# A change to a kernel

A Trainium2 kernel in raw Bass. Each change is traced through the code before it is run; then its result is given, and at the end why.

## The inputs

From the reference program:

~~~python
D_MODEL = 1024
BATCH = 1
SEQ = 1024
DEPTH = 1
N_MLSTM_HEADS = 4
MLSTM_WIDTH = D_MODEL // 2
V_HEAD_DIM = MLSTM_WIDTH // N_MLSTM_HEADS
QK_HEAD_DIM = V_HEAD_DIM // 2
QK_WIDTH = N_MLSTM_HEADS * QK_HEAD_DIM
N_GATES = 4 * N_MLSTM_HEADS
CHUNK = 128
N_FOURIER_GROUPS = 4
FOURIER_WIDTH = D_MODEL - MLSTM_WIDTH
FOURIER_GROUP_DIM = FOURIER_WIDTH // N_FOURIER_GROUPS
MIX_WIDTH = MLSTM_WIDTH + FOURIER_WIDTH
IN_SPLITS = [QK_WIDTH, QK_WIDTH, MLSTM_WIDTH, MLSTM_WIDTH, FOURIER_WIDTH, N_GATES]
IN_COLS = sum(IN_SPLITS)
D_FF = 4 * D_MODEL
N_MOD = 6
ALPHA = (2 * DEPTH) ** 0.25
BETA = (8 * DEPTH) ** -0.25
LN_EPS = 1e-5
_first_inputs = first_inputs
_narrow_inputs = first_inputs
DEPTH_2 = 2
N_HEADS = 8
QK_NOPE = 128
QK_ROPE = 64
V_HEAD = 128
Q_LORA = 384
KV_LORA = 256
ATTN_WIDTH = N_HEADS * V_HEAD
ROPE_THETA = 10000.0
Q_BLOCK = 128
CONV_WIDTH = D_MODEL
CONV_K = 31
RMS_EPS = 1e-6
N_MIXERS = 2
N_MLA = (DEPTH_2 + 1) // 2
N_CONV = DEPTH_2 // 2
HEAD_DIM = 64
def setup_inputs(seed=0):
    out = dict(first_inputs(seed))
    for name, value in second_inputs(seed + 1).items():
        if name != "x":
            out[name + "_2"] = value
    for name, value in third_inputs(seed + 2).items():
        if name != "x":
            out[name + "_3"] = value
    return out
def setup_inputs(seed=0):
    import zlib
    import numpy as np
    out = dict(_drawn_inputs(seed))
    spreads = {}
    factors = {}
    for name, (base, spread) in spreads.items():
        noise = np.random.default_rng([zlib.crc32(name.encode()), seed]).standard_normal(out[name].shape)
        drawn = base * np.exp(spread * noise) if base else spread * noise
        out[name] = __import__('jax').numpy.asarray(drawn.astype(out[name].dtype))
    for name, factor in factors.items():
        out[name] = (out[name] * factor).astype(out[name].dtype)
    return out
~~~

## The kernel

This version passes the check below. Parts that the changes do not touch are left out, as marked.

~~~python
from contextlib import ExitStack
import concourse.bass as bass
from concourse import mybir
F32 = mybir.dt.float32
I32 = mybir.dt.int32
ALU = mybir.AluOpType
ACT = mybir.ActivationFunctionType
AX = mybir.AxisListType
P = 128
SEQ = 1024
D = 1024
NT = SEQ // P
DT = D // P
HALF = 512
# ... lines 15 to 19 left out
    def __init__(self, sem, names, rounds=1, base=0):
        self.sem, self.names, self.rounds, self.turn, self.base = sem, names.split(), rounds, 0, base
    def did(self, name):
        assert self.names[self.turn % len(self.names)] == name, (name, self.names, self.turn)
        self.turn += 1
        return self.sem, 1
    def after(self, i, name):
        return self.sem, self.base + i * len(self.names) + (self.names.index(name) + 1)
    def lead(self):
        return self.sem, len(self.names)
    def all(self, lead=0):
        return self.sem, self.base + (self.rounds + lead) * len(self.names)
# ... lines 32 to 41 left out
STREAM[2] = [("mla_in", 14, 8), ("mla_heads", 8, 10), ("mla_out", 8, 8), ("conv_in", 24, 8), ("conv_out", 8, 8)]
# ... lines 43 to 49 stand in the diff
              ("conv_b_in", 24), ("conv_dw_w", 248), ("conv_dw_b", 8), ("conv_ln_g", 8), ("conv_ln_b", 8),
# ... lines 51 to 60 left out
def build(nc, io, out):
    with ExitStack() as ctx:
        def sb(name, shape, dt=F32):
            return ctx.enter_context(nc.sbuf_tensor(name, shape, dt))
        def sem(name):
            return ctx.enter_context(nc.semaphore(name))
        X = sb("X", [P, DT, SEQ])
        H = sb("H", [P, DT, SEQ])
        ABC = sb("ABC", [P, 3 * DT, SEQ])
        A, B, C = ABC[:, 0:DT, :], ABC[:, DT:2 * DT, :], ABC[:, 2 * DT:3 * DT, :]
        Af, Bf, Cf, Hf = (t[:, :, :].rearrange("p m t -> p (m t)") for t in (A, B, C, H))
        ring = sb("ring", [P, RING, SLOT])
        params = sb("params", [P, N_PARAMS])
        kept = sb("kept", [P, 2048])
        ident = sb("ident", [P, P])
# ... lines 76 to 80 left out
        cols = sb("cols", [P, 896])
        small = sb("small", [P, 96])
        bank = ctx.enter_context(nc.psum_tensor("bank", [P, 8, HALF], F32))
        def par(name, m=0, n=1):
            return params[:, PARAM_AT[name] + m:PARAM_AT[name] + m + n]
        eps_ln = par("eps", 0)
        eps_rms = par("eps", 1)
# ... lines 88 to 94 left out
        def steps(tag, names, rounds=1):
            return Steps(sem(tag), names, rounds)
# ... lines 97 to 159 left out
        def half_of(t, m, h):
            return t[:, m, h * HALF:(h + 1) * HALF]
# ... lines 162 to 172 left out
        def in_sequence(kind, names, rounds=1):
# ... lines 174 to 203 left out
                rows = lambda j, *tiles: [f"{what}{k}_{j}" for k in tiles for what in ("scaled", "formed")]
# ... lines 205 to 415 left out
                    self.std = norm_steps(slot, "std", "msq0 mean0 0 msq1 mean1 1" if centred else "0 1")
# ... lines 417 to 426 left out
                    self.std = norm_steps(slot, "std", "0 1")
                    self.spread = norm_steps(slot, "spread", "0 1")
# ... lines 429 to 437 left out
            def all(self):
                return self.done.all() if self.affine else self.out.all()
        def norm_square(act, N, m, h, src, ready, scale=1.0):
# ... lines 441 to 531 left out
        def norm_affine(act, N, j, k, dst, gain, bias, func=ACT.Identity):
# ... lines 533 to 551 left out
            def did(self, what, j):
                return self.dve.did(f"{what}_{j}")
            def after(self, j, what):
                return self.dve.after(0, f"{what}_{j}")
# ... lines 556 to 573 left out
        def seven_product(S, j, slot, lhs, rhs, start=True):
# ... lines 575 to 578 left out
        def seven_products(pe, S, j, rhs, free, ready={}, beside=None):
# ... lines 580 to 616 left out
        if 1 in BLOCKS:
# ... lines 618 to 633 left out
            in_centred, in_scaled, in_ready = (steps(f"in_{what}", " ".join(f"{j}_{k}" for j, k in IN_ORDER))
                                               for what in ("centred", "scaled", "ready"))
            rstd_rows = A[:, 4, :]
# ... lines 637 to 642 stand in the diff
            channel_dft = steps("channel_dft", "low0 low1 high0 high1 low2 high2 low3 high3 middle")
            channel_taken_v = steps("channel_taken_vector", "low0 low1 high0 high1 middle")
# ... lines 645 to 651 stand in the diff
            cell_zero = steps("cell_zero", "zeroed")
            CELLS = 2 * NT
# ... lines 654 to 658 left out
            cell_dve = steps("cell_vector", in_turn(("masked", "queries", "values", "probs"), ("neg", "guard", "den", "recip", "state")))
# ... lines 660 to 680 left out
            spread = B[:, 2:4, :]
# ... lines 682 to 689 left out
            hid_restored = sem("hid_restored")
            t3_up, t2_up, t4_up = (fours(X[:, n:n + 2, :]) for n in (0, 2, 4))
            t3_down, t2_down, t4_down = (fours(B[:, n:n + 2, :]) for n in (0, 2, 4))
            down_part = B[:, 7, :].rearrange("p (n t) -> p n t", n=2)
            def last_summed(m, h):
# ... lines 695 to 701 stand in the diff
            folded_in = [kept[:, 2 * P + g * HALF:2 * P + (g + 1) * HALF] if g < 2 else folded[:, g, :] for g in range(4)]
# ... lines 703 to 705 left out
            R = 64
            RC = 36
            row = lambda k: Cf[0:R, k * SEQ:(k + 1) * SEQ]
# ... lines 709 to 716 stand in the diff
            ends = small[0:R, 8:48].rearrange("p (k c) -> p k c", k=5)
            decays = small[:, 48:80].rearrange("p (n c) -> p n c", n=4)
            recips = small[:, 80:96].rearrange("p (k h) -> p k h", k=4)
            at = 0
# ... lines 721 to 724 left out
            weights_t = [carve(512) for _ in range(2)]
            probs_t = [norm_room[:, 512 * n:512 * n + 512] for n in range(2)]
            values = [carve(516, "p (h v) -> p h v", h=4) for _ in range(2)]
            queries = [carve(256, "p (q t) -> p q t", q=2) for _ in range(2)]
            keys_tok = [carve(256, "p (h k) -> p h k", h=4) for _ in range(2)]
# ... lines 730 to 745 left out
        def b1_sync(sp):
# ... lines 747 to 768 left out
                        ada(n)
            for name in ["dft", "mix"] + [f"{w}{g}" for g in range(FF_GROUPS) for w in ("up", "down")]:
                stream(sp, name)
        def b1_gpsimd(pool):
            pool.dma_start(gate_w, io["gate_w"]).then_inc(gates_landed, 16)
            pool.dma_start(chan_dft, io["chan_dft"]).then_inc(fourier_landed, 16)
            S = seven_proj
            pool.wait_ge(*in_ready.all())
# ... lines 777 to 782 left out
            nc.gpsimd.tensor_tensor(t4_proj, quarter(H, 1, 0), t2_proj, ALU.subtract).then_inc(*rhs_proj.did("t4"))
# ... lines 784 to 789 stand in the diff
            pool.dma_start(X[:, :, :], io["x"]).then_inc(x_again, 16)
            pool.wait_ge(*channel_dft.all())
            pool.dma_start(kept[:, 0:14 * P], io["lstm_const"]).then_inc(lstm_landed, 16)
            pool.wait_ge(*rows_pe.after(0, "em"))
            pool.wait_ge(*rows_act.after(0, "r_em"))
            pool.wait_ge(*rows_dve.after(0, "dec"))
# ... lines 796 to 861 left out
        def b1_tensor(pe):
# ... lines 863 to 905 left out
            for first in (0, 4):
                for h in range(2):
# ... lines 908 to 913 left out
                    for k in range(first, first + 4):
# ... lines 915 to 918 left out
                        for m in range(2):
                            mm = nc.tensor.matmul(bank[:, 2 * m + h, :], ring[:, m, k * P:(k + 1) * P], half_of(H, k, h),
                                                  start=(k == 0), stop=(k == DT - 1), skip_group_check=True)
# ... lines 922 to 937 stand in the diff
            pe.wait_ge(*seven_proj.after(5, "c21"))
            pe.wait_ge(*seven_proj.act.all())
            for s, b in ((0, 0), (1, 0), (0, 1), (1, 1), (2, 0), (2, 1), (3, 0), (3, 1)):
# ... lines 941 to 946 left out
                    for g in (2 * b, 2 * b + 1):
                        at = (g % 2) * 256
# ... lines 949 to 967 left out
            for g in range(4):
# ... lines 969 to 977 left out
                for s in range(4):
                    mm = nc.tensor.matmul(odd[:, 0:1], spectra[:, s, g, 0:P], par("alternate"), start=False, stop=(s == 3),
                                          skip_group_check=True)
# ... lines 981 to 984 left out
# ... lines 985 to 991 stand in the diff
            pe.wait_ge(*rows_dve.all())
            pe.wait_ge(*cell_zero.all())
# ... lines 994 to 1007 stand in the diff
                for h in range(4):
                    mm = nc.tensor.transpose(bank[:, 7, h * P:(h + 1) * P], A[:, 4 + h, now], ident[:, :])
                mm.then_inc(*cell_pe.did(f"values{n}"))
                if n:
                    pe.wait_ge(*cell_dve.after(0, f"probs{n - 1}"))
                for h in range(4):
                    rows = half_rows(h)
                    mm = nc.tensor.matmul(bank[:, 2 + h % 2, h // 2 * P:(h // 2 + 1) * P], A[rows, 2 + h // 2, now], A[rows, h // 2, now],
                                          start=True, stop=True, skip_group_check=True)
# ... lines 1017 to 1023 stand in the diff
                pe.wait_ge(*cell_dve.after(0, f"probs{n}"))
                if n:
                    pe.wait_ge(*cell_act.after(0, f"out{n - 1}"))
                if n >= 2:
                    pe.wait_ge(*cell_dve.after(0, f"state{n - 2}"))
# ... lines 1029 to 1113 left out
        def b1_scalar(act):
# ... lines 1115 to 1133 left out
            for j, k in IN_ORDER:
# ... lines 1135 to 1141 left out
                nc.scalar.activation(half_of(H, k, j), half_of(H, k, j), ACT.Identity, scale=mod[:, 8 + k:9 + k], bias=mod[:, k:k + 1]
                                     ).then_inc(*in_ready.did(f"{j}_{k}"))
# ... lines 1144 to 1153 stand in the diff
                    n = 2 * (j - 3) + m
                    nc.scalar.activation(B[:, n, :], B[:, n, :], ACT.Sigmoid).then_inc(*out_gates.did(f"g{n}"))
            for j in range(7):
# ... lines 1157 to 1159 left out
                nc.scalar.activation(v_part[:, j % 2, :], seven_proj.bank(j, 0), ACT.Identity).then_inc(*seven_proj.act.did("p1"))
                if j in (4, 5):
# ... lines 1162 to 1168 stand in the diff
                    act.wait_ge(*rows_act.after(0, "exp"))
                    nc.scalar.activation(r_t, r_t, ACT.Ln, bias=1.0).then_inc(*rows_act.did("ln"))
            act.wait_ge(*rows_dve.after(0, "wi"))
            nc.scalar.activation(r_wi, r_wi, ACT.Exp).then_inc(*rows_act.did("r_wi"))
            act.wait_ge(*rows_dve.after(0, "wk"))
            nc.scalar.activation(r_wk, r_wk, ACT.Exp).then_inc(*rows_act.did("r_wk"))
# ... lines 1175 to 1180 stand in the diff
                    nc.scalar.activation(spectra[:, s, 2 * b:2 * b + 2, :], bank[:, 2 * (s % 2) + b, :],
# ... lines 1182 to 1185 left out
            act.wait_ge(*rows_dve.all())
            act.wait_ge(*cell_zero.all())
            def head_norm(c):
                n = at_ripe[c]
                for h in range(4):
                    last = nc.scalar.activation(sums[:, 0, c, h * P:(h + 1) * P], sums[:, 0, c, h * P:(h + 1) * P], ACT.Identity,
                                                scale=head_rstd[:, n, h:h + 1], bias=head_bias[:, n, h:h + 1])
                last.then_inc(*head_act.did(f"norm{c}"))
            for n in range(-1, CELLS):
                if n + 1 < CELLS:
                    i, d, c, now = cell_of(n + 1)
                    col = lambda k, h: token_cols[:, k, c, 32 * d + h:32 * d + h + 1]
                    act.wait_ge(*cell_dve.after(0, f"masked{n + 1}"))
                    rows = weights_t[(n + 1) % 2]
                    for h in range(4):
                        last = nc.scalar.activation(rows[:, h * P:(h + 1) * P], rows[:, h * P:(h + 1) * P], ACT.Exp, bias=col(0, h))
# ... lines 1202 to 1208 stand in the diff
                    i, d, c, now = cell_of(n)
                    act.wait_ge(*cell_dve.after(0, f"recip{n}"))
# ... lines 1211 to 1215 left out
            nc.scalar.activation(head_std[:, 0:4], head_mv[:, 0:4, :, 1], ACT.Sqrt, bias=eps_ln).then_inc(*head_act.did("std_early"))
# ... lines 1217 to 1263 left out
        def b1_vector(v):
# ... lines 1265 to 1302 left out
            def rows_reset():
                v.wait_ge(*ada_dve.all())
                nc.vector.memset(r_r, 1.0).then_inc(*rows_dve.did("reset1"))
                v.wait_ge(*rows_dve.after(0, "reset1"))
                nc.vector.memset(starts[0:4, :, 0:1], 0.0)
# ... lines 1308 to 1313 stand in the diff
                nc.vector.memset(ends, 0.0)
                nc.vector.memset(r_b, 0.0)
                nc.vector.memset(r_m, 0.0).then_inc(*rows_dve.did("zero"))
                v.wait_ge(*rows_dve.after(0, "zero"))
            def rows_sum(rows, turn, name):
                nc.vector.tensor_tensor_scan(r_b[rows, ::turn], r_r[rows, ::turn], r_f[rows, ::turn], 0.0, ALU.mult, ALU.add
                                             ).then_inc(*rows_dve.did(name))
            def rows_max(rows, turn, name):
                nc.vector.tensor_tensor_scan(r_m[rows, ::turn], r_f[rows, ::turn], r_i[rows, ::turn], 0.0, ALU.add, ALU.max
                                             ).then_inc(*rows_dve.did(name))
# ... lines 1324 to 1338 left out
                nc.vector.tensor_tensor(ends[:, 4, :], ends[:, 0, :], ends[:, 1, :], ALU.subtract).then_inc(*rows_dve.did("last"))
# ... lines 1340 to 1446 left out
            def head_recip(name, first, last, std):
                v.wait_ge(*head_act.after(0, std))
                nc.vector.reciprocal(head_rstd[:, first:last], head_std[:, first:last]).then_inc(*head_cols_ready.did(f"r_{name}"))
# ... lines 1450 to 1452 left out
            for n in range(-1, CELLS):
                if n + 1 < CELLS:
# ... lines 1455 to 1463 stand in the diff
                        v.wait_ge(*cell_pe.after(0, f"state{m - 2}"))
                    nc.vector.tensor_copy(values[m % 2][:, :, 0:P], bank[:, 7, :].rearrange("p (h v) -> p h v", h=4)
                                          ).then_inc(*cell_dve.did(f"values{m}"))
                    v.wait_ge(*cell_pe.after(0, f"scores{m}"))
                    v.wait_ge(*cell_act.after(0, f"weights{m}"))
                    nc.vector.tensor_tensor(by_side(probs_t[m % 2]), bank[:, 2:4, 0:256].rearrange("p e (q t) -> p e q t", q=2),
                                            by_side(weights_t[m % 2]), ALU.mult).then_inc(*cell_dve.did(f"probs{m}"))
                if n >= 0:
                    i, d, c, now = cell_of(n)
# ... lines 1473 to 2257 left out
        if 3 in BLOCKS:
# ... lines 2259 to 2305 left out
            head_sum = kept[:, 0:8 * P].rearrange("p (m r) -> p m r", m=8)
            head_spread = kept[:, 8 * P:16 * P].rearrange("p (m r) -> p m r", m=8)
            row_min = lambda n, e, part: cols[:, 8 * part + 2 * (n % 4) + e:8 * part + 2 * (n % 4) + e + 1]
# ... lines 2309 to 2314 stand in the diff
            shift_zero = steps("shift_zero", "zeroed")
# ... lines 2316 to 2325 stand in the diff
            y_ = r_
            a_, b_, g_ = B[:, 4:8, :], C[:, 0:4, :], C[:, 4:8, :]
# ... lines 2328 to 2334 stand in the diff
            pair_spread = kept[:, 4 * P:8 * P].rearrange("p (m r) -> p m r", m=4)
            pair_ones = kept[:, 8 * P:9 * P]
            decay_last = cols[:, 16:80].rearrange("p (m c) -> p m c", m=4)
            lnx_sum = norm_room[:, 0:4 * P].rearrange("p (m r) -> p m r", m=4)
            lnx_spread = norm_room[:, 4 * P:8 * P].rearrange("p (m r) -> p m r", m=4)
            lnx_ones = norm_room[:, 8 * P:9 * P]
            lnx_squares, rows_std, rows_recip = H[:, 0:4, :], H[:, 4, :], H[:, 5, :]
# ... lines 2342 to 2523 left out
        def b3_tensor(pe):
            def qk_sums():
# ... lines 2526 to 2545 stand in the diff
                            (10, 0, 0): lambda: qk_spread(4, 5), (11, 0, 0): lambda: qk_spread(6, 7)})
# ... lines 2547 to 2563 left out
            def values_turned(pair, half, b):
                for n in range(4):
                    at = (4 * half + n) * P
# ... lines 2567 to 2663 left out
            linear(pe, "lora3", lambda k: B[:, 5, :], 8, 12)
# ... lines 2665 to 2681 stand in the diff
                    pe.wait_ge(*(prep_act.after(0, f"sum{m - 2}") if m >= 2 else prep_dve.after(0, f"kk{m + 2}")))
# ... lines 2683 to 2685 left out
                    mm.then_inc(*prep_pe.did(f"bonus{m}"))
# ... lines 2687 to 2812 left out
            def head_sums(h):
                for m in range(4):
# ... lines 2815 to 2822 stand in the diff
                mix_rows(m, 0, 0)
# ... lines 2824 to 2827 left out
            for h in range(2):
                for m in range(4):
                    n = 4 * h + m
                    if n == 3:
                        pe.wait_ge(*lnx_act.after(0, "std1"))
# ... lines 2833 to 2840 stand in the diff
            linear(pe, "mix3", lambda k: C[:, k, :], 2,
# ... lines 2842 to 2844 left out
            for m, h in order(0, 2):
# ... lines 2846 to 2848 left out
                for k in range(DT):
# ... lines 2850 to 2855 left out
                    mm = nc.tensor.matmul(bank[:, 2 * m + h, :], ring[:, s % RING, k * P:(k + 1) * P],
                                          H[:, k, h * HALF:(h + 1) * HALF], start=(k == 0), stop=(k == DT - 1),
                                          skip_group_check=True)
# ... lines 2859 to 2918 left out
        def b3_scalar(act):
            def squares(m, h):
                if m < DT:
                    act.wait_ge(*took("qkv3", m, h))
                    nc.scalar.activation(half_of(C, m, h), half_of(A, m, h), ACT.Square).then_inc(*qk_act.did(f"{m}_{h}"))
# ... lines 2924 to 2930 stand in the diff
                act.wait_ge(*dil_pe.after(0, f"vturn{pair}_{half}"))
# ... lines 2932 to 2939 left out
            def out_kept(n):
                pair, b = UNITS[n]
                now = slice(b * P, (b + 1) * P)
# ... lines 2943 to 3007 left out
            for n, h in order(4, 14):
                raw_copy(n, h)
                if (n, h) == (4, 0):
                    act.wait_ge(*prep_dve.after(0, "scan3"))
                    nc.scalar.activation(decay_from, cum, ACT.Exp, scale=0.6065306597126334).then_inc(*prep_act.did("from"))
                    act.wait_ge(*prep_act.after(0, "from"))
                if (n, h) == (5, 0):
                    nc.scalar.activation(decay_to, cum, ACT.Exp, scale=-0.6065306597126334).then_inc(*prep_act.did("to"))
                if (n, h) == (6, 0):
                    key_squares(2)
# ... lines 3018 to 3025 stand in the diff
# ... lines 3026 to 3078 left out
            for h in range(2):
                act.wait_ge(*lnx_pe.after(0, f"sums{h}"))
                nc.scalar.activation(rows_std[:, h * HALF:(h + 1) * HALF], bank[:, 4 + h, :], ACT.Sqrt, bias=par("eps", 2),
                                     scale=1.0 / 64).then_inc(*lnx_act.did(f"std{h}"))
# ... lines 3083 to 3099 left out
            for j in range(4):
                act.wait_ge(*down_pe.after(j, "p1"))
                act.wait_ge(*(down_dve.after(j - 2, "c21_v") if j >= 2 else seven_gu.after(20, "up0")))
                nc.scalar.activation(v_part[:, j % 2, :], bank[:, down_bank["p1"], :], ACT.Identity).then_inc(*down_act.did("v"))
        def b3_vector(v):
# ... lines 3105 to 3111 stand in the diff
                                               ALU.mult, ALU.mult).then_inc(*qk_dve.did(f"scaled{m}"))
            def masked(n, i):
# ... lines 3114 to 3117 left out
                at = (NT - 1 - b) * P
# ... lines 3119 to 3178 left out
            def own(name):
                v.wait_ge(*prep_dve.after(0, name))
# ... lines 3181 to 3222 left out
            for m in range(4):
                v.wait_ge(*took("lora3", m, 1))
                nc.vector.tensor_tensor_scan(cum[:, m, :], reset, lw[:, m, :], 0.0, ALU.mult, ALU.add).then_inc(*prep_dve.did(f"scan{m}"))
# ... lines 3226 to 3228 left out
            for n, h in order(4, 14):
                shift(n, h)
                if (n, h) == (6, 0):
                    key(2)
# ... lines 3233 to 3243 stand in the diff
                if (n, h) == (8, 0):
# ... lines 3245 to 3327 left out
            def gate_rows(j, first, last):
                for k in range(first, last):
                    norm_out(v, rms_ff3, j, k, half_of(H, k, j), half_of(X, k, j), par("norm2_g", k))
# ... lines 3331 to 3468 left out
def _host_arrays(i):
    import numpy as np
    f = lambda name: np.asarray(i[name], np.float32)
    arrays = {"x": np.ascontiguousarray(f("x")[0].T.reshape(DT, P, SEQ).transpose(1, 0, 2)),
              "ident": np.eye(P, dtype=np.float32)}
    parts = {"eps": np.tile(np.array([1e-5, 1e-6, 64e-5], np.float32), (P, 1))}
    tile_cols = lambda v: v.reshape(-1, P).T
# ... lines 3476 to 3490 stand in the diff
        w_ada = f("w_ada")[0]
# ... lines 3492 to 3495 left out
        parts["c_cols"] = tile_cols(f("c").reshape(D))
# ... lines 3497 to 3503 left out
        scale = 1.0 / np.sqrt(SEQ * P)
# ... lines 3505 to 3507 left out
        parts["alternate"] = (1.0 - 2.0 * (np.arange(P) % 2)).astype(np.float32)[:, None]
# ... lines 3509 to 3517 stand in the diff
        arrays["lstm_const"] = const.reshape(P, 14 * P)
    if 2 in BLOCKS:
# ... lines 3520 to 3541 left out
        parts["inv_freq"] = np.tile(freq, 4)[:, None].astype(np.float32)
        const = np.zeros((P, 9, P), np.float32)
# ... lines 3544 to 3550 left out
    if 3 in BLOCKS:
# ... lines 3552 to 3569 left out
        head_const = np.zeros((P, 16, P), np.float32)
        pair_const = np.zeros((P, 9, P), np.float32)
# ... lines 3572 to 3582 stand in the diff
        c = np.arange(SEQ)[None, :]
# ... lines 3584 to 3586 left out
        bias = np.where(count > 0, np.log(np.maximum(count, 1)), -1e30)[None] - slopes[:, None, None] * far * (count > 0)
# ... lines 3588 to 3598 left out
def kernel(**inputs):
# ... lines 3600 to 3603 left out
    arrays, io = {}, {}
    for name, a in _host_arrays(inputs).items():
        arrays[f"in_{name}"] = a
        io[name] = nc.dram_tensor(f"in_{name}", a.shape, mybir.dt.from_np(a.dtype), kind="ExternalInput").ap()
# ... lines 3608 to 3612 left out
~~~

## The check

Each version is built for the chip and then run in the instruction-level simulator with its race detector on. The run must end, and the outputs must be finite and agree with the reference within bounds. A version can fail by a data race, a semaphore race, a deadlock, NaN or inf, wrong values, a read of memory that it has not written, or a refusal by the build. The simulator fills memory that was never written with NaN and refuses most reads of bytes that still belong to an earlier tile.

## Change 1, to the kernel above

~~~diff
--- before.py
+++ after.py
@@ -43,7 +43,7 @@
 STREAM[3] = [("qkv3", 12, 8), ("rwl", 4, 8), ("lora3", 12, 1), ("rw3", 10, 8), ("mix3", 8, 8), ("gu3", 44, 8), ("ffn3", 16, 11)]
 ALPHA_1 = 2.0 ** 0.25
 N_PARAM_LOADS = 2
-PARAM_SPEC = [("eps", 3), ("alternate", 1), ("q_scale", 8), ("b_gate", 1), ("c_cols", 8),
+PARAM_SPEC = [("eps", 3), ("alternate", 1), ("q_scale", 8), ("b_gate", 1), ("i_rows", 1), ("c_cols", 8),
               ("b_ada", 48), ("mlstm_norm_w", 4), ("ln1_g", 8), ("ln1_b", 8), ("b_ff1", 32),
               ("b_ff2", 8), ("ln2_g", 8), ("ln2_b", 8),
               ("mla_norm_g", 8), ("mla_q_norm_g", 3), ("mla_kv_norm_g", 2), ("inv_freq", 1), ("conv_norm_g", 8),
@@ -637,6 +637,7 @@
             into_ff = Twofold("into_ff", kept[:, :], "ln1_g", "ln1_b", eps_ln, eps_ln, shifted=True)
             into_mla = Twofold("into_mla", X[:, 0:2, :].rearrange("p m t -> p (m t)"), "ln2_g", "ln2_b", eps_ln, eps_rms, shifted=False)
             gates_landed = sem("gates_landed")
+            forget_landed = sem("forget_landed")
             fourier_landed = sem("fourier_landed")
             gate_products = steps("gate_products", "both")
             folds = steps("folds", " ".join(f"even{g} odd{g}" for g in range(4)))
@@ -645,7 +646,7 @@
             channel_taken_a = steps("channel_taken_scalar", "low2 high2 low3 high3")
             position_dft = steps("position_dft", "g0 g1 g2")
             position_odd = steps("position_odd", "g0 g1 g2 g3")
-            rows_act = steps("rows_scalar", "i z abs exp ln r_wi r_wk r_em r_dec")
+            rows_act = steps("rows_scalar", "raw0 raw1 i abs exp ln r_wi r_wk r_em r_dec r_twice wi_twice")
             rows_dve = steps("rows_vector", "reset1 reset2 logf zero cumf cumb mf mb ends1 ends2 prev r c wi last wk dec cols decay")
             rows_pe = steps("rows_tensor", "c wk em decay")
             lstm_landed = sem("lstm_landed")
@@ -695,7 +696,7 @@
                 return taken("down3", 6) if m < 6 else took("down3", m, h)
             def up_done(g, q, n):
                 return banks_free, EV_LEAD + 2 * START[f"up{g}"][0] + 4 * q + n
-            gate_w = Cf[:, 0:SEQ].rearrange("p (k n) -> p k n", k=DT)
+            gate_w = Cf[:, 0:HALF].rearrange("p (k n) -> p k n", k=DT)
             chan_dft = kept[:, 0:2 * P]
             spectra = Hf[:, 0:4 * SEQ].rearrange("p (s g n) -> p s g n", s=4, g=4)
             folded = norm_sums.rearrange("p w j t -> p (w j) t")
@@ -709,8 +710,9 @@
             r_i, r_z, r_t, r_f, r_b, r_c, r_r, r_wi = (row(k) for k in range(8))
             r_m, r_wk, r_em = r_z, r_i, r_f
             chunked = lambda r: r.rearrange("p (c s) -> p c s", s=P)
-            sel_head = kept[0:R, 0:8 * P].rearrange("p (n q) -> p n q", n=8)
-            sel_pair = kept[0:R, 8 * P:12 * P].rearrange("p (n q) -> p n q", n=4)
+            r_r_twice, r_wi_twice = Cf[:, 6 * SEQ:7 * SEQ], Cf[:, 7 * SEQ:8 * SEQ]
+            sel_head = kept[:, 0:8 * P].rearrange("p (n q) -> p n q", n=8)
+            sel_pair = kept[:, 8 * P:12 * P].rearrange("p (n q) -> p n q", n=4)
             half_rows = lambda h: slice(64 * (h % 2), 64 * (h % 2) + 64)
             causal = kept[:, 12 * P:14 * P].rearrange("p (d q) -> p d q", d=2)
             token_cols = cols[:, 0:3 * NT * RC].rearrange("p (k c r) -> p k c r", k=3, c=NT)
@@ -784,6 +786,9 @@
             seven_lhs(pool, S, 0, "s3", "s4")
             pool.wait_ge(*gate_products.all())
             nc.gpsimd.tensor_tensor(quarter(H, 0, 1), quarter(H, 0, 1), quarter(H, 0, 0), ALU.subtract).then_inc(*rhs_proj.did("t1"))
+            pool.wait_ge(*rows_act.after(0, "i"))
+            for at in (0, 32):
+                pool.dma_start(r_z[at:at + 4, :], r_z[at + 4:at + 8, :]).then_inc(forget_landed, 16)
             for j in range(1, 7):
                 seven_lhs(pool, S, j, "s1", "s2", "s3", "s4")
             pool.wait_ge(*S.done(6, 4))
@@ -922,16 +927,16 @@
                             if k == DT - 1:
                                 mm.then_inc(products_done, 1)
             pe.wait_ge(gates_landed, 16)
-            for h in range(2):
-                for k in range(DT):
-                    mm = nc.tensor.matmul(bank[:, 4 + h, :], gate_w[:, k, :],
-                                          H[:, k, h * HALF:(h + 1) * HALF], start=(k == 0), stop=(k == DT - 1))
+            for k in range(DT):
+                for h in range(2):
+                    mm = nc.tensor.matmul(bank[64 * h:64 * h + 64, 4, :], gate_w[:, k, :], half_of(H, k, h),
+                                          start=(k == 0), stop=(k == DT - 1), skip_group_check=True)
             mm.then_inc(*gate_products.did("both"))
             proj_rhs = (quarter(H, 0, 0), quarter(H, 1, 0), quarter(H, 1, 1), quarter(H, 0, 1), t2_proj, t3_proj, t4_proj)
             for j in range(7):
                 ready = {0: {"p6": [taken("proj", 2), rhs_proj.after(0, "t2")], "p5": [rhs_proj.after(0, "t1")],
                              "p4": [rhs_proj.after(0, "t4")]},
-                         1: {"p1": [rows_act.after(0, "z")]}}.get(j, {})
+                         1: {"p1": [rows_act.after(0, "raw1")]}}.get(j, {})
                 seven_products(pe, seven_proj, j, proj_rhs, lambda i, slot: seven_proj.after(i, {3: "w", 4: "c21", 7: "c22"}[slot]), ready)
             pe.wait_ge(fourier_landed, 16)
             pe.wait_ge(*folds.after(0, "odd1"))
@@ -985,7 +990,7 @@
             pe.wait_ge(lstm_landed, 16)
             pe.wait_ge(*rows_act.all())
             for n in range(4):
-                mm = nc.tensor.matmul(bank[:, 7, n * NT:(n + 1) * NT], sel_pair[:, n, :], ends[:, 3, :],
+                mm = nc.tensor.matmul(bank[:, 7, n * NT:(n + 1) * NT], sel_pair[0:R, n, :], ends[:, 3, :],
                                       start=True, stop=True)
             mm.then_inc(*rows_pe.did("decay"))
             pe.wait_ge(*taken("dft"))
@@ -994,14 +999,16 @@
             def cell_front(n):
                 i, d, c, now = cell_of(n)
                 if n:
-                    pe.wait_ge(*cell_dve.after(0, f"masked{n - 1}"))
-                for h in range(4):
-                    nc.tensor.matmul(bank[:, 0, h * P:(h + 1) * P], sel_head[:, 4 * d + h, :], r_r[:, now],
-                                     start=True, stop=True)
-                if n:
+                    pe.wait_ge(*cell_dve.after(0, f"queries{n - 1}"))
                     pe.wait_ge(*cell_act.after(0, f"keys{n - 1}"))
+                group = lambda q: slice(64 * q + 32 * d, 64 * q + 32 * d + 32)
+                for e in range(2):
+                    for q in range(2):
+                        nc.tensor.matmul(bank[:, q, e * P:(e + 1) * P], sel_head[group(q), 4 * d + 2 * q + e, :], r_r_twice[group(q), now],
+                                         start=True, stop=True, skip_group_check=True)
                 for q in range(2):
-                    mm = nc.tensor.matmul(bank[:, 1, q * P:(q + 1) * P], sel_pair[:, 2 * d + q, :], r_wi[:, now], start=True, stop=True)
+                    mm = nc.tensor.matmul(bank[:, q, 2 * P:3 * P], sel_pair[group(q), 2 * d + q, :], r_wi_twice[group(q), now],
+                                          start=True, stop=True, skip_group_check=True)
                 mm.then_inc(*cell_pe.did(f"bcast{n}"))
                 if n:
                     pe.wait_ge(*cell_dve.after(0, f"values{n - 1}"))
@@ -1017,7 +1024,7 @@
                 mm.then_inc(*cell_pe.did(f"scores{n}"))
                 pe.wait_ge(*cell_dve.after(0, f"queries{n}"))
                 for q in range(2):
-                    mm = nc.tensor.transpose(bank[:, 1, 256 + q * P:256 + (q + 1) * P], A[:, 2 + q, now], ident[:, :])
+                    mm = nc.tensor.transpose(bank[:, q, 3 * P:4 * P], A[:, 2 + q, now], ident[:, :])
                 mm.then_inc(*cell_pe.did(f"keys{n}"))
             def cell_back(n):
                 i, d, c, now = cell_of(n)
@@ -1144,10 +1151,13 @@
             act.wait_ge(*ada_pe.all())
             take(act, "proj", lambda ps, m, h: nc.scalar.activation(
                 half_of(A, m, h), ps, ACT.Identity, scale=par("q_scale", m)), 0, 2)
-            gate_rows = lambda at: bank[at:at + R, 4:6, :].rearrange("p b t -> p (b t)")
             act.wait_ge(*gate_products.all())
-            nc.scalar.activation(r_i, gate_rows(0), ACT.Identity, bias=par("b_gate")[0:R]).then_inc(*rows_act.did("i"))
-            nc.scalar.activation(r_z, gate_rows(R), ACT.Identity, bias=par("b_gate")[R:2 * R]).then_inc(*rows_act.did("z"))
+            for h in range(2):
+                rows = slice(R * h, R * h + R)
+                nc.scalar.activation(r_z[:, h * HALF:(h + 1) * HALF], bank[rows, 4, :], ACT.Identity, bias=par("b_gate")[rows]
+                                     ).then_inc(*rows_act.did(f"raw{h}"))
+            act.wait_ge(*rows_act.after(0, "raw1"))
+            nc.scalar.activation(r_i, r_z, ACT.Identity, scale=par("i_rows")[0:R]).then_inc(*rows_act.did("i"))
             def out_gate(j):
                 act.wait_ge(*seven_proj.after(j, "c21"))
                 for m in range(2):
@@ -1162,7 +1172,8 @@
                     out_gate(j - 1)
                 if j == 3:
                     act.wait_ge(*ada_dve.all())
-                    act.wait_ge(*rows_act.after(0, "z"))
+                    act.wait_ge(*rows_act.after(0, "i"))
+                    act.wait_ge(forget_landed, 32)
                     nc.scalar.activation(r_t, r_z, ACT.Abs).then_inc(*rows_act.did("abs"))
                     act.wait_ge(*rows_act.after(0, "abs"))
                     nc.scalar.activation(r_t, r_t, ACT.Exp, scale=-1.0).then_inc(*rows_act.did("exp"))
@@ -1175,6 +1186,10 @@
             nc.scalar.activation(r_em, r_m, ACT.Exp, scale=-1.0).then_inc(*rows_act.did("r_em"))
             act.wait_ge(*rows_dve.after(0, "dec"))
             nc.scalar.activation(ends[:, 3, :], ends[:, 3, :], ACT.Exp).then_inc(*rows_act.did("r_dec"))
+            act.wait_ge(*rows_dve.after(0, "r"))
+            nc.scalar.activation(r_r_twice[R:2 * R], r_r, ACT.Identity).then_inc(*rows_act.did("r_twice"))
+            act.wait_ge(*rows_act.after(0, "r_wi"))
+            nc.scalar.activation(r_wi_twice[R:2 * R], r_wi, ACT.Identity).then_inc(*rows_act.did("wi_twice"))
             for s in (2, 3):
                 for b, half in enumerate(("low", "high")):
                     act.wait_ge(*channel_dft.after(0, f"{half}{s}"))
@@ -1202,7 +1217,7 @@
                     last.then_inc(*cell_act.did(f"weights{n + 1}"))
                     act.wait_ge(*cell_pe.after(0, f"keys{n + 1}"))
                     for h in range(4):
-                        last = nc.scalar.activation(keys_tok[(n + 1) % 2][:, h, :], bank[:, 1, 256 + h * 64:256 + h * 64 + 64],
+                        last = nc.scalar.activation(keys_tok[(n + 1) % 2][:, h, :], bank[:, h // 2, 384 + h % 2 * 64:448 + h % 2 * 64],
                                                     ACT.Identity, scale=col(1, h))
                     last.then_inc(*cell_act.did(f"keys{n + 1}"))
                 if n >= 0:
@@ -1308,6 +1323,7 @@
                 nc.vector.memset(starts[32:36, :, P - 1:P], 0.0).then_inc(*rows_dve.did("reset2"))
             def rows_log():
                 v.wait_ge(*rows_act.after(0, "ln"))
+                v.wait_ge(forget_landed, 32)
                 nc.vector.scalar_tensor_tensor(r_f, r_z, 0.0, r_t, ALU.min, ALU.subtract).then_inc(*rows_dve.did("logf"))
                 v.wait_ge(*rows_dve.after(0, "logf"))
             def rows_zero():
@@ -1455,9 +1471,10 @@
                     m = n + 1
                     i, d, c, now = cell_of(m)
                     v.wait_ge(*cell_pe.after(0, f"bcast{m}"))
-                    nc.vector.tensor_tensor(weights_t[m % 2].rearrange("p (h t) -> p h t", h=4), bank[:, 0, :].rearrange("p (h t) -> p h t", h=4),
-                                            causal[:, d:d + 1, :].broadcast_to([P, 4, P]), ALU.add).then_inc(*cell_dve.did(f"masked{m}"))
-                    nc.vector.tensor_tensor(queries[m % 2], A[:, 0:2, now], bank[:, 1, 0:256].rearrange("p (q t) -> p q t", q=2),
+                    by_pair = lambda t: t.rearrange("p q (e t) -> p q e t", e=2)
+                    nc.vector.tensor_tensor(by_pair(weights_t[m % 2].rearrange("p (q n) -> p q n", q=2)), by_pair(bank[:, 0:2, 0:2 * P]),
+                                            causal[:, d:d + 1, :].unsqueeze(1).broadcast_to([P, 2, 2, P]), ALU.add).then_inc(*cell_dve.did(f"masked{m}"))
+                    nc.vector.tensor_tensor(queries[m % 2], A[:, 0:2, now], bank[:, 0:2, 2 * P:3 * P],
                                             ALU.mult).then_inc(*cell_dve.did(f"queries{m}"))
                     v.wait_ge(*cell_pe.after(0, f"values{m}"))
                     if m >= 2:
@@ -2309,6 +2326,7 @@
             row_sums = lambda pair: cols[:, 16 + 16 * (pair % 2):32 + 16 * (pair % 2)]
             o_twice, o_std, o_rstd = (cols[:, 16 * n:16 * n + 16] for n in (3, 4, 5))
             one_head = cols[:, 96:98]
+            row_group = lambda g: slice(32 * g, 32 * g + 32)
             pair_banks = lambda b: bank[:, b:b + 2, :].rearrange("p b t -> p (b t)")
             raw = norm_room[:, :].rearrange("p (b t) -> p b t", b=2)
             RW = [12, 13, 4, 5, 6, 7, 0, 1, 2, 3, 8, 9, 10, 11]
@@ -2316,10 +2334,10 @@
             shift_act = steps("shift_scalar", " ".join(f"{m}_{h}" for m, h in order(0, 14)))
             shift_dve = steps("shift_vector", " ".join(f"{m}_{h}" for m, h in order(0, 14)))
             lora_act = steps("lora_scalar", "tanh sigmoid")
-            prep_act = steps("prep_scalar", "kk0 sq0 kk1 sq1 from to kk2 sq2 kk3 sq3 norm0 norm1 sum0 sum1 sum2 sum3")
+            prep_act = steps("prep_scalar", "kk0 sq0 kk1 sq1 from to kk2 sq2 kk3 sq3 norm sum0 sum1 sum2 sum3")
             prep_pe = steps("prep_tensor", "sums spread0 spread1 spread2 spread3 bonus0 bonus1 bonus2 bonus3")
             prep_dve = steps("prep_vector", "reset0 reset1 ones_rk scan0 scan1 scan2 scan3 t0 key0 t1 key1 t2 key2 t3 key3 "
-                                            "guard0 recip0 guard1 recip1 last kk0 kk1 rk0 rk1 r0 r1 b0 a0 b1 a1 kk2 kk3 b2 a2 b3 a3 "
+                                            "guard recip last kk0 kk1 rk0 rk1 r0 r1 b0 a0 b1 a1 kk2 kk3 b2 a2 b3 a3 "
                                             "rk2 rk3 r2 r3 kf0 kf1 kf2 kf3 bf0 bf1 bf2 bf3")
             prep_pool = steps("prep_gpsimd", "bonus0 bonus1 bonus2 bonus3")
             r_, k_, v_ = A[:, 0:4, :], A[:, 4:8, :], B[:, 0:4, :]
@@ -2328,7 +2346,7 @@
             lw, cum, bonus = X[:, 0:4, :], X[:, 4:8, :], X[:, 4:8, :]
             decay_from, decay_to = lw, cum
             squares3, rk_ = B[:, 0:4, :], B[:, 2:4, :]
-            rows_norm = [kept[:, 9 * P:13 * P], cols[:, 128:640]]
+            rows_norm = kept[:, 9 * P:13 * P]
             ones_rk = [ring[:, m, 8 * P:9 * P] for m in range(4)]
             reset = B[:, 3, :]
             pair_sum = kept[:, 0:4 * P].rearrange("p (m r) -> p m r", m=4)
@@ -2526,20 +2544,23 @@
                 pe.wait_ge(heads_landed, 16)
                 pe.wait_ge(*rms_last.out.all())
                 pe.wait_ge(*qk_act.after(0, "7_1"))
-                for h in range(2):
-                    for m in range(DT):
-                        mm = nc.tensor.matmul(bank[:, 4 + h, :], head_sum[:, m, :], C[:, m, h * HALF:(h + 1) * HALF],
-                                              start=(m == 0), stop=(m == DT - 1))
+                for p in range(0, DT, 2):
+                    for h in range(2):
+                        for m in (p, p + 1):
+                            mm = nc.tensor.matmul(bank[row_group(2 * h + m % 2), 4, :], head_sum[:, m, 0:32], half_of(C, m, h),
+                                                  start=(p == 0), stop=(p == DT - 2), skip_group_check=True)
                 mm.then_inc(*qk_pe.did("sums"))
             def qk_spread(*tiles_):
                 pe.wait_ge(*qk_dve.after(0, "recip"))
-                for m in tiles_:
-                    if m >= 2:
-                        pe.wait_ge(*qk_dve.after(0, f"scaled{m - 2}"))
-                    for h in range(2):
-                        mm = nc.tensor.matmul(bank[:, 4 + 2 * (m % 2) + h, :], head_spread[:, m, :],
-                                              B[:, 5, h * HALF:(h + 1) * HALF], start=True, stop=True)
-                    mm.then_inc(*qk_pe.did(f"spread{m}"))
+                for h in range(2):
+                    for m in tiles_:
+                        if h == 0 and m >= 2:
+                            pe.wait_ge(*qk_dve.after(0, f"scaled{m - 2}"))
+                        group = row_group(2 * h + m % 2)
+                        mm = nc.tensor.matmul(bank[:, 4 + 2 * (m % 2) + h, :], head_spread[group, m, :], B[group, 5, 0:HALF],
+                                              start=True, stop=True)
+                        if h:
+                            mm.then_inc(*qk_pe.did(f"spread{m}"))
             linear(pe, "qkv3", lambda k: H[:, k, :], ready=rms_in3.ready,
                    between={(0, 0, 4): lambda: two_stats3(pe), (1, 0, 3): lambda: two_spreads3(pe),
                             (8, 0, 3): qk_sums, (8, 1, 0): lambda: qk_spread(0, 1), (9, 1, 0): lambda: qk_spread(2, 3),
@@ -2665,17 +2686,22 @@
             def norm_sums3():
                 pe.wait_ge(rwkv_landed, 16)
                 pe.wait_ge(*prep_act.after(0, "sq3"))
-                for h in range(2):
-                    for m in range(4):
-                        mm = nc.tensor.matmul(bank[:, 4 + h, :], pair_sum[:, m, :], squares3[:, m, h * HALF:(h + 1) * HALF],
-                                              start=(m == 0), stop=(m == 3))
+                for p in range(0, 4, 2):
+                    for h in range(2):
+                        for m in (p, p + 1):
+                            mm = nc.tensor.matmul(bank[row_group(2 * h + m % 2), 4, :], pair_sum[:, m, 0:32], half_of(squares3, m, h),
+                                                  start=(p == 0), stop=(p == 2), skip_group_check=True)
                 mm.then_inc(*prep_pe.did("sums"))
             def norm_spreads3(*tiles_):
-                for m in tiles_:
-                    pe.wait_ge(*prep_dve.after(0, f"kk{m - 2}" if m >= 2 else "recip1"))
-                    for h in range(2):
-                        mm = nc.tensor.matmul(bank[:, 6 - 2 * (m % 2) + h, :], pair_spread[:, m, :], rows_norm[h], start=True, stop=True)
-                    mm.then_inc(*prep_pe.did(f"spread{m}"))
+                for h in range(2):
+                    for m in tiles_:
+                        if h == 0:
+                            pe.wait_ge(*prep_dve.after(0, f"kk{m - 2}" if m >= 2 else "recip"))
+                        group = row_group(2 * h + m % 2)
+                        mm = nc.tensor.matmul(bank[:, 6 - 2 * (m % 2) + h, :], pair_spread[group, m, :], rows_norm[group, :],
+                                              start=True, stop=True)
+                        if h:
+                            mm.then_inc(*prep_pe.did(f"spread{m}"))
             def bonus_sums3(*tiles_):
                 for m in tiles_:
                     pe.wait_ge(*prep_dve.after(0, f"rk{m}"))
@@ -2815,8 +2841,8 @@
                     pe.wait_ge(*lnx_act.after(0, f"square{m}_{h}"))
                     if m == 0:
                         pe.wait_ge(*lnx_dve.after(0, f"centre{h}_1"))
-                    mm = nc.tensor.matmul(bank[:, 4 + h, :], lnx_sum[:, m, :], half_of(lnx_squares, m, h),
-                                          start=(m == 0), stop=(m == 3), skip_group_check=True)
+                    mm = nc.tensor.matmul(bank[row_group(m), 4 + h, :], lnx_sum[:, m, 0:32], half_of(lnx_squares, m, h),
+                                          start=True, stop=True, skip_group_check=True)
                 mm.then_inc(*lnx_pe.did(f"sums{h}"))
             pe.wait_ge(mix_back, 16)
             for m in range(2):
@@ -2833,8 +2859,8 @@
                     if h:
                         pe.wait_ge(*lnx_dve.after(0, f"scale{m}_0"))
                     pe.wait_ge(*lnx_dve.after(0, f"recip{h}"))
-                    nc.tensor.matmul(bank[:, (6, 7, 4, 5)[m], :], lnx_spread[:, m, :], rows_recip[:, h * HALF:(h + 1) * HALF],
-                                     start=True, stop=True).then_inc(*lnx_pe.did(f"spread{m}_{h}"))
+                    nc.tensor.matmul(bank[:, (6, 7, 4, 5)[m], :], lnx_spread[row_group(m), m, :],
+                                     rows_recip[row_group(m), h * HALF:(h + 1) * HALF], start=True, stop=True).then_inc(*lnx_pe.did(f"spread{m}_{h}"))
             for h in range(2):
                 for m in range(2):
                     mix_rows(m, h, 4).then_inc(products_done, 1)
@@ -2924,7 +2950,7 @@
             kept_rows = lambda ps, m, h: nc.scalar.activation(half_of(ABC, m, h), ps, ACT.Identity)
             take(act, "qkv3", kept_rows, 0, 8, between=squares)
             act.wait_ge(*qk_pe.after(0, "sums"))
-            nc.scalar.activation(B[:, 4, :], pair_banks(4), ACT.Sqrt, bias=eps_rms).then_inc(*qk_act.did("std"))
+            nc.scalar.activation(B[:, 4, 0:HALF], bank[:, 4, :], ACT.Sqrt, bias=eps_rms).then_inc(*qk_act.did("std"))
             take(act, "qkv3", kept_rows, 8, 12)
             act.wait_ge(*qk_dve.all())
             def values_kept(pair, half, b):
@@ -3018,8 +3044,7 @@
                     key_squares(3)
                 if (n, h) == (6, 1):
                     act.wait_ge(*prep_pe.after(0, "sums"))
-                    for j in range(2):
-                        nc.scalar.activation(rows_norm[j], bank[:, 4 + j, :], ACT.Sqrt).then_inc(*prep_act.did(f"norm{j}"))
+                    nc.scalar.activation(rows_norm, bank[:, 4, :], ACT.Sqrt).then_inc(*prep_act.did("norm"))
                 if (n, h) == (8, 1):
                     bonus_rows(0)
                     bonus_rows(1)
@@ -3105,7 +3130,7 @@
             v.wait_ge(*qk_act.after(0, "std"))
             v.wait_ge(heads_landed, 16)
             nc.vector.tensor_copy(one_head, head_sum[:, 0, 0:2]).then_inc(*qk_dve.did("select"))
-            nc.vector.reciprocal(B[:, 5, :], B[:, 4, :]).then_inc(*qk_dve.did("recip"))
+            nc.vector.reciprocal(B[:, 5, 0:HALF], B[:, 4, 0:HALF]).then_inc(*qk_dve.did("recip"))
             for m in range(DT):
                 v.wait_ge(*qk_pe.after(0, f"spread{m}"))
                 nc.vector.scalar_tensor_tensor(A[:, m, :], A[:, m, :], par("qk_g", m), pair_banks(4 + 2 * (m % 2)),
@@ -3233,11 +3258,10 @@
                 if (n, h) == (7, 0):
                     key(3)
                 if (n, h) == (6, 1):
-                    for j in range(2):
-                        v.wait_ge(*prep_act.after(0, f"norm{j}"))
-                        nc.vector.tensor_scalar(rows_norm[j], rows_norm[j], 1e-12, None, ALU.max).then_inc(*prep_dve.did(f"guard{j}"))
-                        own(f"guard{j}")
-                        nc.vector.reciprocal(rows_norm[j], rows_norm[j]).then_inc(*prep_dve.did(f"recip{j}"))
+                    v.wait_ge(*prep_act.after(0, "norm"))
+                    nc.vector.tensor_scalar(rows_norm, rows_norm, 1e-12, None, ALU.max).then_inc(*prep_dve.did("guard"))
+                    own("guard")
+                    nc.vector.reciprocal(rows_norm, rows_norm).then_inc(*prep_dve.did("recip"))
                 if (n, h) == (7, 1):
                     v.wait_ge(*prep_act.after(0, "to"))
                     nc.vector.tensor_copy(decay_last, decay_to[:, :, L - 1::L]).then_inc(*prep_dve.did("last"))
@@ -3476,15 +3500,18 @@
     if 1 in BLOCKS:
         parts["q_scale"] = np.tile(np.array([0.125] * 2 + [1.0] * 6, np.float32), (P, 1))
         parts["b_gate"] = np.zeros((P, 1), np.float32)
-        gate_w = np.zeros((D, P), np.float32)
+        parts["i_rows"] = np.zeros((P, 1), np.float32)
+        gate_w = np.zeros((D, 64), np.float32)
         w_in, b_gate = f("w_in")[0], f("b_gate")[0]
         for kind in range(2):
             for d in range(2):
                 at = 8 * d + 4 * kind
-                rows = slice(64 * kind + 32 * d, 64 * kind + 32 * d + 4)
-                parts["b_gate"][rows, 0] = b_gate[at:at + 4]
+                rows = slice(32 * d + 4 * kind, 32 * d + 4 * kind + 4)
+                for h in range(2):
+                    parts["b_gate"][64 * h + rows.start:64 * h + rows.stop, 0] = b_gate[at:at + 4]
+                parts["i_rows"][rows] = 1.0 - kind
                 gate_w[:, rows] = w_in[:, 2048 + at:2048 + at + 4]
-        arrays["gate_w"] = gate_w.reshape(DT, P, P).transpose(1, 0, 2)
+        arrays["gate_w"] = gate_w.reshape(DT, P, 64).transpose(1, 0, 2)
         arrays["c"] = f("c").reshape(D)
         for name in ("b_ada", "mlstm_norm_w", "ln1_g", "ln1_b", "b_ff1", "b_ff2", "ln2_g", "ln2_b"):
             parts[name] = tile_cols(f(name).reshape(-1))
@@ -3509,9 +3536,10 @@
         const = np.zeros((P, 14, P), np.float32)
         for d in range(2):
             for h in range(4):
-                const[32 * d + h, 4 * d + h, :] = 1.0
                 e = 64 * (h % 2)
-                const[32 * d + h, 8 + 2 * d + h // 2, e:e + 64] = 1.0
+                for at in (32 * d + h, 64 + 32 * d + h):
+                    const[at, 4 * d + h, :] = 1.0
+                    const[at, 8 + 2 * d + h // 2, e:e + 64] = 1.0
         s, t = np.meshgrid(np.arange(P), np.arange(P), indexing="ij")
         const[:, 12] = np.where(s <= t, 0.0, -1e30)
         const[:, 13] = np.where(s >= t, 0.0, -1e30)
@@ -3572,11 +3600,15 @@
         for e in range(2):
             rows = slice(64 * e, 64 * e + 64)
             for m in range(8):
-                head_const[rows, m, 2 * m + e] = 1.0 / 64
-                head_const[2 * m + e, 8 + m, rows] = -0.125 if m < 4 else 1.0
+                at = 2 * (m // 2) + e
+                head_const[rows, m, at] = 1.0 / 64
+                for group in (m % 2, 2 + m % 2):
+                    head_const[32 * group + at, 8 + m, rows] = -0.125 if m < 4 else 1.0
             for m in range(4):
-                pair_const[rows, m, 2 * m + e] = 1.0
-                pair_const[2 * m + e, 4 + m, rows] = 1.0
+                at = 2 * (m // 2) + e
+                pair_const[rows, m, at] = 1.0
+                for group in (m % 2, 2 + m % 2):
+                    pair_const[32 * group + at, 4 + m, rows] = 1.0
             pair_const[rows, 8, rows] = 1.0
         arrays["head_const"], arrays["pair_const"] = head_const.reshape(P, -1), pair_const.reshape(P, -1)
         t = np.arange(P)[:, None]
~~~

### Trace

1. Hunks in order.
 - `PARAM_SPEC`: adds the one-column `i_rows`.
 - New semaphore `forget_landed`.
 - `rows_act`: now 12 names, `raw0 raw1 i abs … r_dec r_twice wi_twice`.
 - `gate_w`: narrowed to `Cf[:, 0:HALF]`.
 - `r_r_twice`, `r_wi_twice`: all partitions of Cf 6144:8192. `sel_head`, `sel_pair`: 128 partitions.
 - Pool: two DMAs inside `r_z`.
 - Gate matmuls: both halves into bank 4, partitions 0:64 and 64:128.
 - Decay matmul: sliced to `0:R`.
 - `cell_front`: 32-row matmuls and key transposes into banks 0 and 1.
 - Scalar: `raw0`, `raw1`, `i`, the `forget_landed` wait, two copies to partitions 64:128, new key read addresses.
 - Vector, block 1: a `forget_landed` wait, masked and queries reads from two banks.
 - Block 3: `row_group`; `norm`/`guard`/`recip` replace pairs; `rows_norm` is one [128,512]; the qk, norm and lnx sums and spreads are packed by 32 partitions.
 - Host: the constants for all of this.

2. Gate product. `gate_w` is 512 columns = 8 × 64, matching `gate_w.reshape(DT, P, 64)`. For k=0 both matmuls have `start`, h=0 on quadrants 0 and 1, h=1 on quadrants 2 and 3 of bank 4. Does the second start clear the first group's bits? The Trainium skill's PSUM page makes the zero region bank × quadrants written, so the groups are independent. They are column tiles with the same rows, which may share a bank. At k=7 the last matmul increments `gate_products`, and matmuls complete in program order. Closed.

3. Gate rows. Column 32d+0..3 is the input gate and 32d+4..7 the forget gate; the bias repeats at 64h. `raw0` and `raw1` read `bank[rows, 4, :]` with the bias on the same rows, and fill both halves of `r_z`. Then `r_i = r_z * i_rows` waits on `raw1`, which counts `raw0` too. Rows 4..7 of `r_i` become 0, as they were with zero weights. `r_i` overlays `gate_w`, but ACT has already waited on `gate_products`.
 PE's later use of the gate bank now waits on `raw1`, the last reader of bank 4. That suffices.

4. Forget copy. Pool waits `rows_act.after(0, "i")` = 3, then copies 4:8 to 0:4 and 36:40 to 32:36. Source and destination are disjoint, and the read by `i` is over. The two DMAs share a semaphore, but both waits are for 32, the total. Abs waits for it; DVE waits for it before `logf`, and the memset of `r_m` (the same bytes as `r_z`) comes after `logf`. Could pool block a cycle? ACT reaches `i` after proj tiles 0 and 1 and `gate_products`, all issued by PE ahead of the seven products that need pool's j=1. No cycle is seen in the printed lines.
 Rows 4..7 now carry a log sigmoid of the forget gate instead of of zero. Both are finite, and the selectors are zero there.

5. `rows_act` order. ACT issues raw0, raw1, i, abs, exp, ln, r_wi, r_wk, r_em, r_dec, r_twice, wi_twice: exactly the list. No printed line still asks for `z`.

6. Second copies. `r_r_twice[R:2R]` is written from `r_r` after rows_dve `r`; ACT had already waited `dec`, later in the list. `wi_twice` waits on its own `r_wi`. PE waits `rows_act.all()` = 12 before any cell. Who else holds partitions 64:128 of those columns? The carving helper is left out. `r_r` and `r_wi` lie in those columns for the whole cell loop, so a full-partition carve cannot reach them. Earlier owners of that upper half are not printed.

7. Broadcast matmuls, cell with d=1. q=0 uses rows 32:64 into bank 0, q=1 uses rows 96:128 into bank 1. Do two row tiles meet in a bank? In one cell bank q only sees group q, so no. The next cell uses the other d, but waits `queries{n-1}`, whose DVE instruction read results of all these matmuls. Start 96 is a position the skill's TensorE page allows.
 Selector check: h=2q+e, row 64q+32d+h, index 4d+h; the host sets `at` = 32d+h and 64+32d+h. For the pair, index 8+2d+h//2 = 8+2d+q. Both match. `sel_pair[0:R]` for the decay keeps the old rows, so nothing is counted twice.

8. Bank 0 and 1 traffic. Columns: 0:256 heads, 256:384 pair scale, 384:512 keys. Does PE write while another engine reads? The broadcast waits `queries{n-1}` (covering masked) and `keys{n-1}` (ACT). The transposes wait `queries{n}`. ACT reads the keys after PE `keys{n}`. No reader overlaps a PE write in either bank.
 Waiting for `keys{n-1}` earlier adds no cycle: ACT's `keys{n-1}` needs the transposes that end `cell_front(n-1)`.
 The transposes use all rows while broadcasts use 32; the `queries{n}` wait separates them in a bank.

9. Cell reads. masked: output [P,2,2,128], PSUM [P,2,2,128], causal [P,1,1,128] broadcast to that; weight slot (2q+e)·128 = h·128, which ACT uses. One PSUM input only. queries: three [P,2,128] shapes. keys: h=3 reads bank 1, 448:512, the second half of transpose q=1. Right.

10. qk sums. For m the column is `at = 2*(m//2)+e`, and group 2h+m%2. m=0,2,4,6 accumulate in group 2h with columns 0,1 / 2,3 / 4,5 / 6,7. Start is at p=0, stop at p=6; each M=32 group is exactly one quadrant, so starts do not disturb each other. All 128 rows of bank 4 are written before Sqrt. Rows with no head give sqrt(eps), finite. `one_head` takes columns 0:2 of m=0, still 1/64.

11. qk spread. m=3, h=1: group 3, bank 7; host row 32·3+2+e, index 8+3. Bank 4+2(m%2)+h pairs with one row group always. Reversed loops: does the h=0 pass wait on something the h=1 pass signals? `qk_spread(2, 3)` waits scaled0 and scaled1, fed by spread0 and spread1 of the previous call. No deadlock. Increments still come as spread2, spread3. All printed calls take two tiles.

12. Norm. Sums m=0,2 and 1,3 with starts p=0, stops p=2. ACT's `norm` reads bank 4 only; guard clamps zero rows to 1e-12, reciprocal 1e12, times zero is 0. Spread banks: even 6,7, odd 4,5, one row group each; bank 4 is rewritten only after `recip`. If one call took all four tiles, m=2 would wait `kk0` before spread0 is signalled. The calls are left out; whether they come in twos is not shown. The DVE order `kk0 kk1 rk0 … kk2 kk3` fits calls of two. The step lists match `norm`, `guard`, `recip`.

13. lnx. Sum m goes to quadrant m of bank 4+h, each its own start and stop; four quadrants fill the 128 rows read by Sqrt. Spread m reads row group m; pair_const has groups (m%2, 2+m%2), which contain m for m = 0..3, at the same `at`. Bank (6,7,4,5)[m] sees row group m alone. The waits on `std1`, `scale{m}_0` and `recip` are unchanged, so no row tile writes a bank still being read.

14. Weighing. No printed line fails. What remains is the unseen `norm_spreads3` calls, the former owner of C's upper half, and builder acceptance of the tiles at partition 96. The riskiest new access is the concurrent row-tiled writing of banks 0 and 1, closed by `pe.wait_ge(*cell_dve.after(0, f"queries{n - 1}"))` and the `keys{n - 1}` wait beside it. The forecast is a pass.

Verdict before the run: it passes the check (chance of passing: 82 in 100).

### Result

The version passed the check.

## Why change 1 passed

A near version failed with a data race:

~~~text
RaceCondition: Single-core race (core 0)
WRITE(ABC) without proper synchronization with prior op WRITE(ABC) that updates ada_landed2 to 80, but this WRITE only waited on ada_landed2 >= 64. The prior op is SDMA packets on HWDGE queue of SP (qSPDynamicHW) engines 0,1,2,3,4,5,6,7,8,9,10,11,12,13,14,15 (#31 on engine 0).
Prior Instruction I-102 :  SP DMACopy wait:S[ada_landed2]>=64 out=[dt.float32@ABC_set+18432:[[24576, 128], [1, 1024]]] in=[dt.float32@in_ada_set+2359296:[[1024, 128], [1, 1024]]] queue=qSPDynamicHW mode=Copy oob_is_err=True cce_op=AluOpType.bypass single_packet=False ant_dge_precooked=True  update:S[ada_landed2]+=16
[cut]
~~~

From that version to this one:

~~~diff
--- before.py
+++ after.py
@@ -638,5 +638,4 @@
             into_mla = Twofold("into_mla", X[:, 0:2, :].rearrange("p m t -> p (m t)"), "ln2_g", "ln2_b", eps_ln, eps_rms, shifted=False)
             gates_landed = sem("gates_landed")
-            forget_zero = steps("forget_zero", "rows")
             forget_landed = sem("forget_landed")
             fourier_landed = sem("fourier_landed")
@@ -774,5 +773,4 @@
                 stream(sp, name)
         def b1_gpsimd(pool):
-            pool.memset(r_z, 0.0).then_inc(*forget_zero.did("rows"))
             pool.dma_start(gate_w, io["gate_w"]).then_inc(gates_landed, 16)
             pool.dma_start(chan_dft, io["chan_dft"]).then_inc(fourier_landed, 16)
@@ -789,8 +787,7 @@
             pool.wait_ge(*gate_products.all())
             nc.gpsimd.tensor_tensor(quarter(H, 0, 1), quarter(H, 0, 1), quarter(H, 0, 0), ALU.subtract).then_inc(*rhs_proj.did("t1"))
-            pool.wait_ge(*rows_act.after(0, "raw1"))
-            pool.wait_ge(*forget_zero.all())
+            pool.wait_ge(*rows_act.after(0, "i"))
             for at in (0, 32):
-                pool.dma_start(r_z[at:at + 4, :], r_t[at + 4:at + 8, :]).then_inc(forget_landed, 16)
+                pool.dma_start(r_z[at:at + 4, :], r_z[at + 4:at + 8, :]).then_inc(forget_landed, 16)
             for j in range(1, 7):
                 seven_lhs(pool, S, j, "s1", "s2", "s3", "s4")
@@ -1158,8 +1155,8 @@
             for h in range(2):
                 rows = slice(R * h, R * h + R)
-                nc.scalar.activation(r_t[:, h * HALF:(h + 1) * HALF], bank[rows, 4, :], ACT.Identity, bias=par("b_gate")[rows]
+                nc.scalar.activation(r_z[:, h * HALF:(h + 1) * HALF], bank[rows, 4, :], ACT.Identity, bias=par("b_gate")[rows]
                                      ).then_inc(*rows_act.did(f"raw{h}"))
             act.wait_ge(*rows_act.after(0, "raw1"))
-            nc.scalar.activation(r_i, r_t, ACT.Identity, scale=par("i_rows")[0:R]).then_inc(*rows_act.did("i"))
+            nc.scalar.activation(r_i, r_z, ACT.Identity, scale=par("i_rows")[0:R]).then_inc(*rows_act.did("i"))
             def out_gate(j):
                 act.wait_ge(*seven_proj.after(j, "c21"))
~~~

The easiest place to break was where `raw0` and `raw1` land before the row work begins. This version writes `r_z`, `Cf[0:64, 1024:2048]`, which the older kernel also wrote at this point, after `gate_products`. `r_t` is first written by `Abs`, after `act.wait_ge(*ada_dve.all())`.

The near version put the raw rows in `r_t`. Its message names SP's `I-102`, which writes `ABC_set+18432`, 1024 columns on 128 partitions. `C` starts at 16 x 1024 = 16384, so this is `Cf` 2048:3072, exactly `r_t`. That DMA raises `ada_landed2` to 80; the later write was covered only to 64.

The message, cut as printed, does not show the later instruction. Likely it is the `raw0` activation: the last printed waits ahead of it are `ada_pe.all()` and `gate_products`, and the `ada_dve.all()` wait comes only later. The memset of `r_z` does not touch those columns.

The deciding rule comes from the message: a write must be ordered after the DMA that last wrote its bytes. The code supplies the address and the wait. The ada loads' issuing loop is mostly left out, so which columns other loads take is not shown; that none conflicts with `r_z` is what the pass supports.

The trace in hindsight. The forecast was right. One remark in step 7 is false: the `queries` instruction reads only columns 256:384 of banks 0 and 1, not the results of all the broadcast matmuls; the wait still serves, because that instruction comes after `masked` and after the wait on `bcast`. The trace did not meet the near fault: step 3 notes that `raw0` and `raw1` "fill both halves of `r_z`" but never asks which earlier load owned those bytes or why `r_t` would not serve. Steps 2, 7, 8 and 10 to 13 recount correctly on quadrants, row groups and banks. Step 7's "The next cell uses the other d" rested on the left-out `cell_of`. The pass settles for the simulator step 6's owner of the upper half, step 12's unseen calls and the tiles at partition 96. It settles nothing about the chip.

To carry over. When a change moves an early result into a scratch row, find which load last wrote those columns and whether a wait covering its landing comes before the new first write, not merely before the row's old first use.
